# A change to a kernel

A Trainium2 kernel in raw Bass for eight cores. Each change is traced through the code before it is run; then its result is given, and at the end why.

## The inputs

From the reference program:

~~~python
D_MODEL = 2048
BATCH = 8
SEQ = 2048
DEPTH = 1
HEAD_DIM = 128
N_HEADS_SB = 8
N_HEADS_FOX = 8
D_SB = N_HEADS_SB * HEAD_DIM
D_FOX = N_HEADS_FOX * HEAD_DIM
D_FF = -(-8 * D_MODEL // (3 * 256)) * 256
Q_BLOCK = 128
RMS_EPS = 1e-6
SPLIT_SIZES = (D_SB, D_SB, D_SB, D_FOX, D_FOX, D_FOX, N_HEADS_FOX, D_MODEL, D_MODEL)
SPLIT_POINTS = (D_SB, 2 * D_SB, 3 * D_SB,
                3 * D_SB + D_FOX, 3 * D_SB + 2 * D_FOX, 3 * D_SB + 3 * D_FOX,
                3 * D_SB + 3 * D_FOX + N_HEADS_FOX,
                3 * D_SB + 3 * D_FOX + N_HEADS_FOX + D_MODEL)
D_IN = 3 * D_SB + 3 * D_FOX + N_HEADS_FOX + 2 * D_MODEL
kernel_name = "hybrid_stickbreak_forgetting_gated_block"
def setup_inputs(seed: int = 0) -> dict:
    key = jax.random.key(seed)
    ks = jax.random.split(key, 14)
    f32 = jnp.float32
    def dense(k, fan_in, fan_out):
        return jax.random.normal(k, (DEPTH, fan_in, fan_out), f32) * (fan_in ** -0.5)
    def gain(k):
        return 1.0 + 0.02 * jax.random.normal(k, (DEPTH, D_MODEL), f32)
    return {
        "x": jax.random.normal(ks[0], (BATCH, SEQ, D_MODEL), f32),
        "norm_mix_pre": gain(ks[1]),
        "norm_mix_post": gain(ks[2]),
        "w_in": dense(ks[3], D_MODEL, D_IN),
        "b_forget": 3.0 + 0.1 * jax.random.normal(ks[4], (DEPTH, N_HEADS_FOX), f32),
        "w_branch_sb": dense(ks[5], D_SB, D_MODEL),
        "w_branch_fox": dense(ks[6], D_FOX, D_MODEL),
        "w_out": dense(ks[7], D_MODEL, D_MODEL),
        "norm_ffn_pre": gain(ks[8]),
        "norm_ffn_post": gain(ks[9]),
        "w_ffn_gate": dense(ks[10], D_MODEL, D_FF),
        "w_ffn_up": dense(ks[11], D_MODEL, D_FF),
        "w_ffn_down": dense(ks[12], D_FF, D_MODEL),
    }
~~~

## The kernel

This version passes the check below. Parts that the changes do not touch are left out, as marked.

~~~python
import itertools
import numpy as np
import ml_dtypes
from contextlib import ExitStack
import concourse.bass as bass
import concourse.mybir as mybir
from concourse.bass_utils import run_bass_kernel_spmd
F32 = mybir.dt.float32
BF16 = mybir.dt.bfloat16
AF = mybir.ActivationFunctionType
ALU = mybir.AluOpType
D = 2048
S = 2048
NH = 8
DH = 128
DFF = 5632
DIN = 10248
KC = D // 128
FC = DFF // 128
NB = S // 128
NCH = S // 512
EPS = 1e-6
# ... lines 23 to 28 left out
class Res:
    __slots__ = ("name", "w", "rs")
    def __init__(self, name):
        self.name = name
        self.w = None
        self.rs = {}
# ... lines 35 to 39 left out
class Eng:
    def __init__(self, kb, name):
        self.kb = kb
# ... lines 43 to 48 left out
    def wait(self, ev):
# ... lines 50 to 52 left out
        self.prog.append(("w", sem, val))
        self.waited[sem] = val
    def tick(self):
        if self.count >= EPOCH:
            self.sem = self.kb.new_sem("e_" + self.name)
            self.own_sems.add(self.sem)
# ... lines 59 to 61 left out
    def replay(self, eng):
        for it in self.prog:
            if it[0] == "w":
                eng.wait_ge(it[1], it[2])
            else:
                _, calls, sem, inc = it
# ... lines 68 to 74 left out
class KB:
# ... lines 76 to 84 left out
    def new_sem(self, name):
        self.nsem += 1
        return self.stack.enter_context(self.nc.semaphore(f"{name}_{self.nsem}"))
# ... lines 88 to 110 left out
    def op(self, E, meth, kw, reads=(), writes=()):
        return self.group(E, [(meth, kw)], reads, writes)
    def group(self, E, calls, reads=(), writes=()):
        for ev in self._deps(reads, writes):
            if E is self.pe and ev[0] in E.own_sems:
                continue
            E.wait(ev)
        ev = E.tick()
        E.prog.append(("o", list(calls), ev[0], 1))
        self._commit(ev, reads, writes)
        return ev
    def dma(self, Q, ds, out, in_, reads=(), writes=(), gate=()):
        for r in gate:
            if r.w is not None:
                Q.wait(r.w)
        return self.dma_multi(Q, ds, [(out, in_)], reads, writes)
    def turn(self, Q, ds, out, in_, reads=(), writes=()):
        return self.dma_multi(Q, ds, [(out, in_)], reads, writes, "dma_start_transpose")
    def dma_multi(self, Q, ds, pairs, reads=(), writes=(), meth="dma_start"):
        for ev in self._deps(reads, writes):
            Q.wait(ev)
        Q.prog.append(("o", [(meth, dict(out=o, in_=i)) for o, i in pairs], ds.sem, 16))
        ds.count += 16 * len(pairs)
        ev = (ds.sem, ds.count)
        self._commit(ev, reads, writes)
        return ev
class Alloc:
# ... lines 138 to 149 left out
        for it in self.live:
# ... lines 151 to 153 left out
    def kill(self, res):
        keep = []
        for it in self.live:
            (self.dead if it[2] is res else keep).append(it)
        self.live = keep
# ... lines 159 to 177 left out
class Filler:
    def __init__(self, items, total):
        self.items = list(items)
        self.n = len(self.items)
        self.total = max(1.0, float(total))
        self.done = 0.0
        self.out = 0
    def tick(self, w=1.0):
        self.done += w
        want = min(self.n, int(self.n * self.done / self.total + 1e-6))
        while self.out < want:
            self.items[self.out]()
            self.out += 1
    def burst(self, k):
        while k > 0 and self.out < self.n:
            self.items[self.out]()
            self.out += 1
            k -= 1
    def flush(self):
        self.burst(self.n)
class Slot:
    def __init__(self, kb, name, shape, dtype, dma=False):
# ... lines 200 to 202 left out
        self.ds = kb.dsem(name) if dma else None
        self.kb = kb
# ... lines 205 to 207 left out
        kb = self.kb
        kb.al.n += 1
        return kb.nc.alloc_sbuf_tensor_at(f"{self.name}_v{kb.al.n}", shape, dtype, offset=self.off)
def build_nc(debug=None, upto=99):
    nc = bass.Bass("TRN2", target_bir_lowering=False)
    G = {}
    G["xT"] = nc.dram_tensor("xT", [D, S], F32, kind="ExternalInput").ap()
    G["xq"] = nc.dram_tensor("xq", [NCH, 128, KC, 512], F32, kind="ExternalInput").ap()
    G["wqkv_t"] = nc.dram_tensor("wqkv_t", [48, 128, KC, 128], F32, kind="ExternalInput").ap()
    G["wf_t"] = nc.dram_tensor("wf_t", [128, KC, 8], F32, kind="ExternalInput").ap()
    G["wg_t"] = nc.dram_tensor("wg_t", [32, 128, KC, 128], F32, kind="ExternalInput").ap()
    G["wb_t"] = nc.dram_tensor("wb_t", [KC, 128, 2 * NH, 128], F32, kind="ExternalInput").ap()
    G["wo_t"] = nc.dram_tensor("wo_t", [KC, 128, KC, 128], F32, kind="ExternalInput").ap()
    G["wgu_s"] = nc.dram_tensor("wgu_s", [FC // 2, 2, 128, 4096], F32, kind="ExternalInput").ap()
    G["wfd_t"] = nc.dram_tensor("wfd_t", [KC, 128, FC, 128], F32, kind="ExternalInput").ap()
    G["gains_d"] = nc.dram_tensor("gains", [128, 4 * KC], F32, kind="ExternalInput").ap()
    G["bf_d"] = nc.dram_tensor("bfg", [128, 128], F32, kind="ExternalInput").ap()
    G["cbf_d"] = nc.dram_tensor("cbf", [128, 4 * 128], BF16, kind="ExternalInput").ap()
    G["cf_d"] = nc.dram_tensor("cf32", [128, 2 * 128], F32, kind="ExternalInput").ap()
    G["outT"] = nc.dram_tensor("outT", [D, S], F32, kind="ExternalOutput").ap()
    G["OTs"] = nc.dram_tensor("OTs", [2 * NH, DH, S], BF16).ap()
    G["mixs"] = nc.dram_tensor("mixs", [D, S], F32).ap()
    G["hs"] = nc.dram_tensor("hs", [D, S], F32).ap()
    G["wob"] = nc.dram_tensor("wob", [KC, 128, KC, 128], BF16).ap()
    G["fd"] = nc.dram_tensor("fd", [12, 7, 128, 1024], BF16).ap()
    G["ad"] = nc.dram_tensor("ad", [FC, 128, S], BF16).ap()
    G["ffs"] = nc.dram_tensor("ffs", [D, S], F32).ap()
    G["dbg"] = None
    if debug is not None:
        G["dbg"] = {k: nc.dram_tensor("dbg_" + k, shp, dt, kind="ExternalOutput").ap()
                    for k, (shp, dt) in debug.items()}
    with ExitStack() as top:
        arena = top.enter_context(nc.sbuf_tensor("arena", [128, 212736], mybir.dt.uint8))
        kb = KB(nc, top)
        kb.al = Alloc(nc)
        banks = []
# ... lines 244 to 251 left out
        with nc.Block() as block:
            @block.sync
            def _(e):
                kb.sp.replay(e)
            @block.tensor
            def _(e):
                kb.pe.replay(e)
            @block.scalar
            def _(e):
                kb.act.replay(e)
            @block.vector
            def _(e):
                kb.dve.replay(e)
            @block.gpsimd
            def _(e):
                kb.pool.replay(e)
    return nc
def _emit(nc, kb, banks, pairs, G, upto):
    PE, ACT, DVE, POOL, SP = kb.pe, kb.act, kb.dve, kb.pool, kb.sp
    al = kb.al
# ... lines 272 to 276 left out
    OTs, mixs, hs, ffs, dbg = G["OTs"], G["mixs"], G["hs"], G["ffs"], G["dbg"]
    final_events = []
    cbf = Slot(kb, "cbf", [128, 4 * 128], BF16, dma=True)
    cf = Slot(kb, "cf", [128, 2 * 128], F32, dma=True)
    gains = Slot(kb, "gains", [128, 4 * KC], F32, dma=True)
# ... lines 282 to 286 left out
    ones_bf = cbf.t[:, 0:128]
# ... lines 288 to 292 left out
    TH = 1024
    rstd2 = Slot(kb, "rstd2", [128, TH], F32)
# ... lines 295 to 298 left out
    for r_ in uR:
# ... lines 300 to 302 left out
    def finish():
        last = {}
        for sem, val in final_events:
            last[sem] = max(val, last.get(sem, 0))
        for ev in last.items():
            SP.wait(ev)
    def rstd_from_banks(bank_ids, dst_t, dst_r, col0, tmp):
        for i, bi in enumerate(bank_ids):
            bt, br = banks[bi]
            sl = slice(col0 + i * 512, col0 + (i + 1) * 512)
            kb.op(DVE, "tensor_scalar", dict(out=tmp.t[:, 0:512], in0=bt[:, :], scalar1=1.0 / D, scalar2=EPS,
                                             op0=ALU.mult, op1=ALU.add), writes=[br, tmp.r])
            kb.op(ACT, "activation", dict(out=tmp.t[:, 0:512], in_=tmp.t[:, 0:512], func=AF.Ln), writes=[tmp.r])
            kb.op(ACT, "activation", dict(out=dst_t[:, sl], in_=tmp.t[:, 0:512], func=AF.Exp, scale=-0.5),
                  reads=[tmp.r], writes=[dst_r])
# ... lines 318 to 322 left out
    NW = 6
# ... lines 324 to 329 left out
    def take():
        b_ = ring[cnt["r"] % 3]
        cnt["r"] += 1
        return b_
    def ptake():
        b_ = pring[cnt["p"] % 2]
        cnt["p"] += 1
        return b_
    def load_w(upto_n, after=()):
        while cnt["w"] < min(len(wseq), upto_n):
# ... lines 340 to 342 left out
            dst = wbf[n % NW]
            kb.dma(POOL, dst.ds, dst.t[:, :, :], wqkv_t[kind * 24 + j * 8 + i], writes=[dst.r], gate=after)
    def mk_qkv(par):
        sets = []
# ... lines 347 to 357 left out
    def evict(E, dst_ap, dst_r, bank, scale=None):
        bt, br_ = bank
        if E is ACT:
            kw = dict(out=dst_ap, in_=bt, func=AF.Copy)
# ... lines 362 to 369 left out
    def proj_tile(n, tc, E):
        kind, i, j = wseq[n]
        w = wbf[n % NW]
        dst = qkv[i % 2][kind][j]
        st_ = {}
        def half(hf_):
            def f():
                if hf_ == 0:
                    st_["b"] = ptake()
                bt, br_ = st_["b"]
                ks = range(8 * hf_, 8 * hf_ + 8)
                kb.group(PE, [("matmul", dict(out=bt[:, :], lhsT=w.t[:, k, :],
                                              rhs=uT.t[:, k, tc * 512:(tc + 1) * 512],
                                              start=(k == 0), stop=(k == KC - 1))) for k in ks],
                         reads=[w.r, uR[tc]], writes=[br_])
                if hf_ == 1:
                    evict(E, dst.t[:, tc * 512:(tc + 1) * 512], dst.c[tc], (bt[:, :], br_), SCALE if j == 0 else None)
            return f
        def vhalf(hf_):
            def f():
                if hf_ == 0:
                    st_["b"] = ptake()
                bt, br_ = st_["b"]
                for a in (2 * hf_, 2 * hf_ + 1):
                    t0 = tc * 512 + a * 128
                    kb.group(PE, [("matmul", dict(out=bt[:, a * 128:(a + 1) * 128], lhsT=uT.t[:, k, t0:t0 + 128],
                                                  rhs=w.t[:, k, :], start=(k == 0), stop=(k == KC - 1)))
                                  for k in range(KC)],
                             reads=[w.r, uR[tc]], writes=[br_])
                if hf_ == 1:
                    evict(E, dst.t[:, 4 * tc:4 * tc + 4, 0:128], dst.c[tc], (bt.rearrange("p (a b) -> p a b", a=4), br_))
# ... lines 401 to 415 left out
    def norm_sq(tc, j):
        bt, br = banks[6 + tc % 2]
# ... lines 418 to 467 left out
    load_w(2, after=[xs[2].r])
    load_w(4, after=[xs[7].r])
# ... lines 470 to 482 left out
    load_w(6, after=[xs[1].r])
# ... lines 484 to 501 left out
    NKE, NWT = 6, 11
    Wb = [Slot(kb, f"W{i}", [128, 512], BF16) for i in range(4)]
    WT = [Slot(kb, f"WT{i}", [128, 4, 128], BF16, dma=True) for i in range(NWT)]
    be = [Slot(kb, f"be{i}", [128, 512], BF16) for i in range(NKE)]
# ... lines 506 to 514 left out
    for qb in range(NB):
        hi = (qb + 1) * 128
        n = hi
        while hi > 0:
            lo = max(0, hi - 512)
# ... lines 520 to 524 left out
    def sb_A(g, par, qb, n, lo, hi):
        qT, kT, V = qkv[par][0]
        w = hi - lo
        b_, k_, i_, w_, wt = be[g % NKE], ke[g % NKE], In[0], Wb[g % 4], WT[g % NWT]
# ... lines 529 to 534 left out
        kb.group(PE, calls, reads=[qT.c[qb // 4], cbf.r] + kT.c[lo // 512:(hi - 1) // 512 + 1], writes=[zr])
# ... lines 536 to 539 left out
    def sb_S(g, qb, n, lo, hi):
        w = hi - lo
        b_, k_, i_, w_, wt = be[g % NKE], ke[g % NKE], In[0], Wb[g % 4], WT[g % NWT]
# ... lines 543 to 549 left out
    def sb_B(g, hh, par, qb, n, lo, hi):
# ... lines 551 to 554 left out
        nb = (hi - lo) // 128
# ... lines 556 to 569 left out
    def acc(j):
        bt, br_ = banks[6 + j // 2]
# ... lines 572 to 581 left out
        kb.group(PE, calls, reads=[kT.c[b // 4], qT.c[c], cbf.r], writes=[rz])
# ... lines 583 to 596 left out
        kb.group(PE, calls, reads=[V.c[b // 4], p.r], writes=brs)
# ... lines 598 to 624 left out
    def tiles(ns, tcs, then=None):
        out = []
        for n in ns:
            kind, _, j = wseq[n]
# ... lines 629 to 652 left out
    def at(off, name, shape, dtype, dma=False):
        al.top = off
        end = off + int(np.prod(shape[1:])) * (2 if dtype == BF16 else 4)
        for o, e, r in al.live:
            assert not (o < end and off < e), (name, r.name)
        return Slot(kb, name, shape, dtype, dma=dma)
    def gate_tile(w, tc, bi):
        bt, br_ = banks[bi]
        def half(hf_):
            def f():
                kb.group(PE, [("matmul", dict(out=bt[:, :], lhsT=w.t[:, k, :], rhs=uT.t[:, k, tc * 512:(tc + 1) * 512],
                                              start=(k == 0), stop=(k == KC - 1)))
                              for k in range(8 * hf_, 8 * hf_ + 8)], reads=[w.r, uR[tc]], writes=[br_])
            return f
        return [half(0), half(1)]
    def load_A(c):
        for j, src in ((0, wg_t[c]), (1, wg_t[KC + c]), (2, wb_t[c])):
            dst = wg[c % 2][j]
# ... lines 671 to 676 left out
    for i in range(NH):
# ... lines 678 to 681 left out
        fl = Filler(items, 2 * 22)
        fl2 = Filler(late, 2 * 18)
        for t0 in range(0, NU, GR):
# ... lines 685 to 691 left out
            if i == NH - 1 and t0 in (12, 16, 20, 28):
                a_ = {12: 0, 16: 3, 20: 8, 28: 11}[t0]
# ... lines 694 to 729 left out
    for sl in [OT1] + wg[0] + wg[1]:
# ... lines 731 to 735 left out
    NQ = S // 512
    mix_res = [[Res(f"mix{c}_{q}") for q in range(NQ)] for c in range(KC)]
    h_res = [[Res(f"h{c}_{q}") for q in range(NQ)] for c in range(KC)]
    ff_res = [[Res(f"ff{c}_{q}") for q in range(NQ)] for c in range(KC)]
    a_res = [[Res(f"a{f}_{q}") for q in range(NQ)] for f in range(FC)]
    ad = G["ad"]
    wgu_s = G["wgu_s"]
# ... lines 743 to 745 left out
    def at(off_kb, name, shape, dtype, dma=False):
        return at_b(base + int(off_kb * 1024), name, shape, dtype, dma=dma)
    def drop(*slots):
        for s_ in slots:
            al.kill(s_.r)
    stores = {}
    def st2(sl, kind="p"):
        if (sl.name, kind) not in stores:
            stores[(sl.name, kind)] = kb.dsem("st_" + kind + sl.name)
        return stores[(sl.name, kind)]
    def stat_mm(bi, sq_ap, sq_res, c):
        sb_t, sb_r = banks[bi]
        kb.op(PE, "matmul", dict(out=sb_t[:, :], lhsT=ones_bf, rhs=sq_ap, start=(c == 0), stop=(c == KC - 1)),
              reads=[sq_res, cbf.r], writes=[sb_r])
# ... lines 760 to 765 left out
        for r_ in rr:
            al.register(merged.off, merged.off + KC * TH * 2, r_)
    WO = 156.75
    named = {}
    def sat(off, name, shape, dtype):
        sl = at(off, name, shape, dtype)
        if name not in named:
            named[name] = kb.dsem(name)
        sl.ds = named[name]
# ... lines 775 to 783 left out
        return (OT1, EARLY_H.index(hh)) if hh in EARLY_H else (OT2, LATE_H.index(hh))
    def load_OT(hf, tile):
        heads_ = EARLY_H if tile is OT1 else LATE_H
        for a_ in range(0, len(heads_), len(heads_) // 2):
# ... lines 788 to 791 left out
    nb = {"a": 0, "w": 0}
    def P5(hf, filler):
        for c in range(KC):
            wgs, wgf, wb = wg[c % 2]
            first = hf == 0 and c == 0
# ... lines 797 to 803 left out
            def gates(tc):
                q = 2 * hf + tc
                tsl = slice(q * 512, (q + 1) * 512)
# ... lines 807 to 847 left out
    def load_wo(c):
        dst = wo[nb["w"] % 3]
        nb["w"] += 1
        kb.dma(SP, dst.ds, dst.t[:, :, :], wob[c], reads=[wob_r], writes=[dst.r])
    def WOUT(hf, filler, bset):
        pend = []
# ... lines 854 to 856 left out
        for c in range(KC):
            w = wo[(w0 + c) % 3]
            parts = [range(0, 12), range(12, 16)] if c == 0 else [range(0, 16)]
            bb = [banks[bset[(n + tc) % len(bset)]] for tc in range(2)]
            for ks in parts:
                for tc in range(2):
                    bt, br_ = bb[tc]
# ... lines 864 to 869 left out
            for tc in range(2):
                bt, br_ = bb[tc]
# ... lines 872 to 885 left out
    def hpass_items(hf, sbank0, xh, mh, sqh):
        jobs = [(c, tc) for c in range(KC) for tc in range(2)]
        NJ = len(jobs)
# ... lines 889 to 892 left out
        def load(n):
            if n < NJ:
                c, tc, q, tsl = where(n)
# ... lines 896 to 898 left out
        def make(n):
            c, tc, q, tsl = where(n)
            xx, mm = xh[n % len(xh)], mh[n % len(mh)]
            kb.op(DVE, "scalar_tensor_tensor", dict(out=mm.t[:, :], in0=mm.t[:, :], scalar=gains.t[:, KC + c:KC + c + 1],
                                                    in1=rstdm.t[:, tc * 512:(tc + 1) * 512], op0=ALU.mult, op1=ALU.mult),
                  reads=[gains.r, rstdm.r], writes=[mm.r])
            kb.op(POOL, "tensor_tensor", dict(out=mm.t[:, :], in0=mm.t[:, :], in1=xx.t[:, :], op=ALU.add),
                  reads=[xx.r], writes=[mm.r])
            kb.dma(POOL, st2(mm), hs[c * 128:(c + 1) * 128, tsl], mm.t[:, :], reads=[mm.r], writes=[h_res[c][q]])
        def square(n):
            mm, qq = mh[n % len(mh)], sqh[n % len(sqh)]
            kb.op(ACT, "activation", dict(out=qq.t[:, :], in_=mm.t[:, :], func=AF.Square), reads=[mm.r], writes=[qq.r])
        def stat(n):
            c, tc, q, tsl = where(n)
            qq = sqh[n % len(sqh)]
            stat_mm(sbank0 + tc, qq.t[:, :], qq.r, c)
        def item(n):
            def f():
                if n == 0:
                    load(0)
                    load(1)
                load(n + 2)
                if n < NJ:
                    make(n)
                if 1 <= n <= NJ:
                    square(n - 1)
                if 3 <= n:
                    stat(n - 3)
            return f
        def fin():
            rstd_from_banks([sbank0, sbank0 + 1], rstd2.t, rstd2.r, 0, tmpH[0])
        return [item(n) for n in range(NJ + 3)] + [fin]
    tmpH = [tmpB]
    FORM_B = {1: 0, 5: 1, 2: 2, 3: 3, 4: 4, 6: 5, 7: 6}
    def u2_items(hf, Ft, FR, hb):
        def load(k):
            if k < 8:
                for i, sl in enumerate(hb[k % len(hb)]):
                    r = k + 8 * i
                    kb.dma(SP, sl.ds, sl.t[:, :], hs[r * 128:(r + 1) * 128, hf * TH:(hf + 1) * TH],
                           reads=[h_res[r][2 * hf], h_res[r][2 * hf + 1]], writes=[sl.r])
        def mk(k):
            def f():
                if len(hb) > 1:
                    load(k + 1)
                pr = hb[k % len(hb)]
                for i, sl in enumerate(pr):
                    r = k + 8 * i
                    kb.op(DVE, "scalar_tensor_tensor",
                          dict(out=sl.t[:, :], in0=sl.t[:, :], scalar=gains.t[:, 2 * KC + r:2 * KC + r + 1],
                               in1=rstd2.t[:, :], op0=ALU.mult, op1=ALU.mult),
                          reads=[gains.r, rstd2.r], writes=[sl.r])
                B11, B12 = pr[0].t[:, 0:512], pr[0].t[:, 512:1024]
                B21, B22 = pr[1].t[:, 0:512], pr[1].t[:, 512:1024]
                rr = [pr[0].r, pr[1].r]
                for p, a_, b_, op in ((1, B11, B22, ALU.add), (5, B22, None, None), (2, B11, None, None),
                                      (3, B12, B22, ALU.subtract), (4, B21, B11, ALU.subtract),
                                      (6, B11, B12, ALU.add), (7, B21, B22, ALU.add)):
                    dst = Ft.t[:, FORM_B[p], k, :]
                    if b_ is None:
                        kb.op(ACT, "activation", dict(out=dst, in_=a_, func=AF.Copy), reads=rr, writes=[FR[FORM_B[p]]])
                    else:
                        kb.op(DVE, "tensor_tensor", dict(out=dst, in0=a_, in1=b_, op=op), reads=rr,
                              writes=[FR[FORM_B[p]]])
                if len(hb) == 1:
                    load(k + 1)
            return f
        return [lambda: load(0)] + [mk(k) for k in range(8)]
    def mkF(off, name):
        Ft = at(off, name, [128, 7, 8, 512], BF16)
        FR = [Res(f"{name}_{p}") for p in range(7)]
        for i, r_ in enumerate(FR):
            al.register(Ft.off + 8192 * i, Ft.off + 8192 * (i + 1), r_)
        return Ft, FR
    nofill = Filler([], 1)
    N0 = 12
    FORM_A = {1: (0, 3, ALU.add), 5: (0, 1, ALU.add), 2: (2, 3, ALU.add), 3: (0, None, None), 4: (3, None, None),
# ... lines 976 to 1013 stand in the diff
    load_wo(0)
    load_wo(1)
    load_wo(2)
    load_OT(1, OT1)
    load_OT(1, OT2)
    WOUT(0, nofill, [0, 1, 2, 3])
    drop(*wo)
    xh = [sat(WO + 2 * i, f"xh{i}", [128, 512], F32) for i in range(4)]
    mh = [sat(WO + 8 + 2 * i, f"mh{i}", [128, 512], F32) for i in range(2)]
    mh += [sat(WO + 20 + 2 * i, f"mh{2 + i}", [128, 512], F32) for i in range(3)]
    sqh = [at(WO + 26 + i, f"sqh{i}", [128, 512], BF16) for i in range(3)]
    fl = Filler(hpass_items(0, 6, xh, mh, sqh), 28)
    P5(1, fl)
    fl.flush()
    drop(*xh, *mh, *sqh)
    wo = mk_wo()
    nb["w"] = 0
    load_wo(0)
    load_wo(1)
    load_wo(2)
    al.kill(uT.r)
    for r_ in uR:
        al.kill(r_)
    drop(OT1, OT2, *s1, *s2, m1, m2)
    for w_ in wg:
        drop(*w_)
    hb = [[at(108 + 8 * i + 4 * j, f"hb{i}{j}", [128, TH], F32, dma=True) for j in range(2)] for i in range(2)]
    F = [mkF(0, "F0"), None]
    MAT = FC // 2
# ... lines 1043 to 1045 left out
    def mk_dring():
        out = [at(92 + 2 * i, f"formd{i}", [128, 8, 128], BF16) for i in range(8)]
        for sl, ds in zip(out, dring_ds):
            sl.ds = ds
# ... lines 1050 to 1052 left out
    segs = [[(m, i, (0,)) for i in range(N0) for m in range(2)],
            [(m, i, (0, 1)) for i in range(N0, MAT) for m in range(2)],
            [(m, i, (1,)) for i in range(N0) for m in range(2)]]
    sets = []
    steps = []
    seg_end = []
    for si, seg in enumerate(segs):
        s0 = len(sets)
        sets += seg
        if si == 1:
            steps += [(s_, p) for s_ in range(s0, len(sets)) for p in ORDER]
        else:
            steps += [(s0, p) for p in (5, 2, 1)]
            for s_ in range(s0, len(sets)):
                nx = [(s_ + 1, p) for p in (5, 2, 1)] if s_ + 1 < len(sets) else []
                steps += [(s_, 3), (s_, 4)] + nx[0:1] + [(s_, 6)] + nx[1:2] + [(s_, 7)] + nx[2:3]
        seg_end.append(len(steps))
    nS = [len(segs[0]), len(segs[0]) + len(segs[1])]
    is_d = [m == 1 and i < N0 for m, i, _ in sets]
    slot_of = [(s_ - nS[0]) % 2 if nS[0] <= s_ < nS[1] else 0 for s_ in range(len(sets))]
    staged = [s_ for s_ in range(len(sets)) if not is_d[s_]]
    prodS = [(s_, p) for s_ in staged for p in PORD]
    prodD = [(s_, p) for s_ in range(len(sets)) if is_d[s_] for p in PORD]
    use_at = {sp: n for n, sp in enumerate(steps)}
    ready = [10 ** 9] * len(sets)
    nxt = {s_: next((x for x in staged if x > s_ and slot_of[x] == slot_of[s_]), None) for s_ in staged}
    freeS, freeD = list(range(10)), list(range(8))
    held = {}
    npr = [0, 0]
    def load_stage(s_, now):
        m, i, hs_ = sets[s_]
        sl = stage[slot_of[s_]]
        kb.dma(SP, sl.ds, sl.t[:, :, :].rearrange("p a b -> p (a b)"), wgu_s[i, m], writes=[sl.r])
        ready[s_] = now + (4 if len(hs_) == 2 else 7)
    def produce(now, most):
        while npr[1] < len(prodD):
            s_, p = prodD[npr[1]]
            if not freeD or use_at[(s_, p)] > now + 16 or (s_ > nS[0] and now < dring_from[0]):
                break
            npr[1] += 1
            j = freeD.pop(0)
# ... lines 1094 to 1100 stand in the diff
            due = use_at[(s_, p)] <= now + 2
            if not due and (not freeS or now < ready[s_] or k_ >= most or use_at[(s_, p)] > now + 15):
                return
            npr[0] += 1
            j = freeS.pop(0)
            sl, dst = stage[slot_of[s_]], formw[j]
            held[(s_, p)] = (dst, j)
            a_, b_, op = FORM_A[p]
            o = dst.t[:, :, :].rearrange("p a b -> p (a b)")
            if b_ is None:
                kb.op(ACT, "activation", dict(out=o, in_=sl.t[:, a_, :], func=AF.Copy), reads=[sl.r], writes=[dst.r])
            else:
                k_ += 1
                kb.op(DVE, "tensor_tensor", dict(out=o, in0=sl.t[:, a_, :], in1=sl.t[:, b_, :], op=op),
                      reads=[sl.r], writes=[dst.r])
            if p == PORD[-1]:
                if s_ == nS[1] - 1:
                    drop(stage[1])
                    dring[:] = mk_dring()
                    dring_from[0] = now
                if nxt[s_] is not None:
                    load_stage(nxt[s_], now)
    dring_from = [10 ** 9]
# ... lines 1124 to 1126 left out
    fl = Filler(u2_items(0, F[0][0], F[0][1], hb) + pre_items, KC - 1)
    WOUT(1, fl, [0, 1, 2, 3])
    fl.flush()
    al.kill(merged.r)
    for rr in mgR:
        for r_ in rr:
            al.kill(r_)
    drop(*wo, *hb[0], *hb[1], *mixst, *sqm, tmpB)
    sg = [at(164 + 2 * i, f"sg{i}", [128, 512], F32) for i in range(4)] + [None] * 4
    hb1 = [[at(172 + 4 * j, f"hbx{j}", [128, TH], F32, dma=True) for j in range(2)]]
    snap = [[at(180 + 6 * h + 2 * j, f"sn{h}_{j}", [128, 512], F32) for j in range(3)] for h in range(2)]
# ... lines 1138 to 1143 left out
    def evict_gu(s_, p, h):
        m, i, hs_ = sets[s_]
        par = (s_ % 2) if len(hs_) == 1 else h
        bi = par
        P, R, X = banks[0 + bi], banks[2 + bi], banks[4 + (h if len(hs_) == 2 else 0)]
        sn = snap[par]
        if p in (5, 2, 1):
            src = {5: P, 2: R, 1: X}[p]
            dst = sn[{1: 0, 2: 1, 5: 2}[p]]
            kb.op(ACT, "activation", dict(out=dst.t[:, :], in_=src[0][:, :], func=AF.Copy), writes=[src[1], dst.r])
            if p == 1:
                for j in (1, 2):
                    kb.op(POOL, "tensor_tensor", dict(out=sn[0].t[:, :], in0=sn[0].t[:, :], in1=sn[j].t[:, :],
# ... lines 1157 to 1159 left out
        src = {3: P, 4: R, 6: P, 7: R}[p]
        g = sg[4 * h + cidx]
        if m == 0:
            if p in (3, 4):
                kb.op(ACT, "activation", dict(out=g.t[:, :], in_=src[0][:, :], func=AF.Silu), writes=[src[1], g.r])
            else:
                kb.op(DVE, "tensor_tensor", dict(out=g.t[:, :], in0=src[0][:, :], in1=sn[0].t[:, :], op=ALU.add),
                      reads=[sn[0].r], writes=[src[1], g.r])
# ... lines 1168 to 1171 left out
        if p in (3, 4):
            kb.op(DVE, "tensor_tensor", dict(out=ao.t[:, :], in0=src[0][:, :], in1=g.t[:, :], op=ALU.mult),
                  reads=[g.r], writes=[src[1], ao.r])
        else:
            tp = sn[2 if p == 6 else 1]
            kb.op(DVE, "tensor_tensor", dict(out=tp.t[:, :], in0=src[0][:, :], in1=sn[0].t[:, :], op=ALU.add),
                  reads=[sn[0].r], writes=[src[1], tp.r])
            kb.op(DVE, "tensor_tensor", dict(out=ao.t[:, :], in0=tp.t[:, :], in1=g.t[:, :], op=ALU.mult),
# ... lines 1180 to 1182 left out
        kb.dma(SP, ao.ds, ad[f, :, q * 512:(q + 1) * 512], ao.t[:, :], reads=[ao.r], writes=[a_res[f][q]])
    def gu_step(n):
        s_, p = steps[n]
        m, i, hs_ = sets[s_]
        w, j = held.pop((s_, p))
        for h in hs_:
            par = (s_ % 2) if len(hs_) == 1 else h
            P, R, X = banks[0 + par], banks[2 + par], banks[4 + (h if len(hs_) == 2 else 0)]
            bt, br_ = {5: P, 3: P, 6: P, 2: R, 4: R, 7: R, 1: X}[p]
            Ft, FR = F[h]
            fi = FORM_B[p]
            kb.group(PE, [("matmul", dict(out=bt[:, :], lhsT=w.t[:, k, :], rhs=Ft.t[:, fi, k, :],
                                          start=(p in (5, 2, 1) and k == 0), stop=(k == 7),
                                          skip_group_check=(p in (3, 4, 6, 7)))) for k in range(8)],
                     reads=[w.r, FR[fi]], writes=[br_])
            evict_gu(s_, p, h)
        (freeD if is_d[s_] else freeS).append(j)
        if n == seg_end[0] - 1:
            drop(*dring)
            stage[1] = at(92, "stage1", [128, 4, 1024], F32, dma=True)
            load_stage(nS[0] + 1, n)
        produce(n, 2 if len(hs_) == 2 else 1)
    hp1 = hpass_items(1, 6, xh, mh, sqh)
    nA = seg_end[0]
    fl = Filler(hp1, int(nA * 0.55))
    fl2 = None
    for n in range(nA):
        gu_step(n)
        if fl.out < fl.n:
            fl.tick()
        else:
            if fl2 is None:
                drop(*xh, *mh, *sqh, tmpH[0])
                F[1] = mkF(108, "F1")
                fl2 = Filler(u2_items(1, F[1][0], F[1][1], hb1), nA - n - 6)
            fl2.tick()
    fl2.flush()
    drop(*hb1[0])
    for i in range(4):
        sg[4 + i] = at(172 + 2 * i, f"sg{4 + i}", [128, 512], F32)
    for n in range(seg_end[0], seg_end[1]):
        gu_step(n)
    al.kill(F[0][0].r)
    for r_ in F[0][1]:
# ... lines 1227 to 1233 stand in the diff
    def load_a(hf, gi):
        sl = asl[(11 * hf + gi) % NSL]
        kb.dma(SP, sl.ds, sl.t[:, :, :], ad[4 * gi:4 * gi + 4, :, hf * TH:(hf + 1) * TH].rearrange("f p t -> p f t"),
               reads=[a_res[4 * gi + i][2 * hf + j] for i in range(4) for j in range(2)], writes=[sl.r])
    for n in range(seg_end[1], seg_end[2]):
        gu_step(n)
        j = n - seg_end[1]
        if j in (40, 64):
# ... lines 1242 to 1303 stand in the diff
                final_events.append(ev)
                load(n + LA)
# ... lines 1306 to 1334 stand in the diff
        return b_
    ALLG = range(11)
    for hf in range(2):
# ... lines 1338 to 1344 stand in the diff
            fl = nofill
        for c in range(hold_c):
            n = KC * hf + c
            wdc = wd[n % 3]
            if c < 2:
                if c == 0:
# ... lines 1351 to 1364 stand in the diff
            fl.tick()
        if hf == 0:
# ... lines 1367 to 1407 stand in the diff
    s = np.arange(128)[None, :]
    cb = np.concatenate([
        np.ones((128, 128)),
        np.where(s >= j, NEG, 0.0),
        np.where(j > s, NEG, 0.0),
        np.eye(128),
    ], axis=1).astype(ml_dtypes.bfloat16)
    cfm = np.concatenate([(j <= s).astype(np.float32), np.ones((128, 128), np.float32)], axis=1)
    return np.ascontiguousarray(cb), np.ascontiguousarray(cfm)
def make_in_maps(inputs, cores):
    cb, cfm = _consts()
    g = np.stack([np.asarray(inputs[k], np.float32)[0] for k in
                  ("norm_mix_pre", "norm_mix_post", "norm_ffn_pre", "norm_ffn_post")])
    gains = np.ascontiguousarray(g.reshape(4, KC, 128).transpose(2, 0, 1).reshape(128, 4 * KC))
    bfg = np.ascontiguousarray(np.broadcast_to(
        np.tile(np.asarray(inputs["b_forget"], np.float32)[0], NB)[None, :], (128, 128)))
    def tiles(w):
        w = np.asarray(w, np.float32)
        K_, N_ = w.shape
        return np.ascontiguousarray(w.reshape(K_ // 128, 128, N_ // 128, 128).transpose(2, 1, 0, 3))
    def quads(w):
        K_, N_ = w.shape
        t = w.reshape(2, K_ // 256, 128, N_ // 256, 2, 128).transpose(3, 2, 4, 0, 1, 5)
# ... lines 1431 to 1434 left out
    shared = {
# ... lines 1436 to 1440 left out
        "wgu_s": np.ascontiguousarray(np.stack([quads(np.asarray(inputs["w_ffn_gate"], np.float32)[0]),
                                                quads(np.asarray(inputs["w_ffn_up"], np.float32)[0])], axis=1)),
        "wfd_t": tiles(np.asarray(inputs["w_ffn_down"], np.float32)[0]),
        "gains": gains, "bfg": bfg, "cbf": cb, "cf32": cfm,
# ... lines 1445 to 1447 left out
    for b in cores:
# ... lines 1449 to 1451 left out
        maps.append(m)
# ... lines 1453 to 1459 left out
~~~

## The check

Each version is built for the chip and then run in the instruction-level simulator with its race detector on. The run must end, and the outputs must be finite and agree with the reference within bounds. A version can fail by a data race, a semaphore race, a deadlock, NaN or inf, wrong values, a read of memory that it has not written, or a refusal by the build. The simulator fills memory that was never written with NaN and refuses most reads of bytes that still belong to an earlier tile. The race detector takes semaphore waits and drains, with what follows from them, as order. Queue order serves between TensorE's matmuls and transposes, except in the row-tile case below; on another engine it does not order a compute instruction's write after an earlier compute instruction's read, whatever the distance. It also counts as data races, when nothing orders them, two engines on one PSUM bank and 32-partition quadrant, reads included; two matmuls from different row tiles of one tiling mode into one bank and quadrant; and two Pool instructions in which different Q7 cores both read or both write the same 16 partitions, the cores being counted from each operand's start partition. A wait on an engine's compute instruction covers its earlier compute instructions. Most reads of SBUF or PSUM bytes last written under another tensor's name are refused, padding included.

## Change 1, to the kernel above

~~~diff
--- before.py
+++ after.py
@@ -976,38 +976,30 @@
               6: (2, 0, ALU.subtract), 7: (1, 3, ALU.subtract)}
     PORD = (5, 2, 6, 1, 3, 4, 7)
     fd = G["fd"]
-    fd_res = [[Res(f"fd{i}_{j}") for j in range(2)] for i in range(N0)]
-    ps = [at(WO + 20 * i, f"ps{i}", [128, 4, 512], F32, dma=True) for i in range(2)]
-    pf = at(WO + 28, "pf", [128, 7, 512], BF16, dma=True)
+    fd_res = [[Res(f"fd{i}_{j}") for j in range(7)] for i in range(N0)]
+    ps = at(WO + 20, "ps", [128, 4, 1024], F32, dma=True)
+    pf = [at(WO + 2 * i, f"pf{i}", [128, 1024], BF16, dma=True) for i in range(6)]
     def pre_load(j):
-        if j < 2 * N0:
-            i, hv = j // 2, j % 2
-            kb.dma(SP, ps[j % 2].ds, ps[j % 2].t[:, :, :],
-                   wgu_s[i, 1].rearrange("p (a b) -> p a b", a=4)[:, :, hv * 512:(hv + 1) * 512], writes=[ps[j % 2].r])
+        if j < N0:
+            kb.dma(SP, ps.ds, ps.t[:, :, :].rearrange("p a b -> p (a b)"), wgu_s[j, 1], writes=[ps.r])
     def pre_make(j):
-        def f():
-            i, hv = j // 2, j % 2
-            if j == 0:
-                pre_load(0)
-            pre_load(j + 1)
-            src = ps[j % 2]
-            for x, p in enumerate(PORD):
-                a_, b_, op = FORM_A[p]
-                o = pf.t[:, x, :]
-                if b_ is None:
-                    kb.op(ACT, "activation", dict(out=o, in_=src.t[:, a_, :], func=AF.Copy), reads=[src.r],
-                          writes=[pf.r])
-                else:
-                    kb.op(DVE, "tensor_tensor", dict(out=o, in0=src.t[:, a_, :], in1=src.t[:, b_, :], op=op),
-                          reads=[src.r], writes=[pf.r])
-            kb.dma(SP, pf.ds, fd[i, :, :, hv * 512:(hv + 1) * 512].rearrange("x p b -> p x b"), pf.t[:, :, :],
-                   reads=[pf.r], writes=[fd_res[i][hv]])
-        return f
+        for x, p in enumerate(PORD):
+            a_, b_, op = FORM_A[p]
+            dst = pf[(7 * j + x) % 6]
+            if b_ is None:
+                kb.op(ACT, "activation", dict(out=dst.t[:, :], in_=ps.t[:, a_, :], func=AF.Copy), reads=[ps.r],
+                      writes=[dst.r])
+            else:
+                kb.op(DVE, "tensor_tensor", dict(out=dst.t[:, :], in0=ps.t[:, a_, :], in1=ps.t[:, b_, :], op=op),
+                      reads=[ps.r], writes=[dst.r])
+            kb.dma(SP, dst.ds, fd[j, x], dst.t[:, :], reads=[dst.r], writes=[fd_res[j][x]])
+        pre_load(j + 1)
     load_OT(0, OT2)
-    fl = Filler([pre_make(j) for j in range(2 * N0)], 29)
+    pre_load(0)
+    fl = Filler([(lambda j: (lambda: pre_make(j // 2) if j % 2 == 1 else None))(j) for j in range(2 * N0)], 2 * N0)
     P5(0, fl)
     fl.flush()
-    drop(*ps, pf)
+    drop(ps, *pf)
     wo = mk_wo()
     mixst = [at(WO + 29.5 + 2 * i, f"mixst{i}", [128, 512], F32, dma=True) for i in range(3)]
     sqm = [at(WO + 35.5 + i, f"sqm{i}", [128, 512], BF16) for i in range(2)]
@@ -1094,7 +1086,7 @@
             dst = dring[j]
             held[(s_, p)] = (dst, j)
             kb.dma(SP, dst.ds, dst.t[:, :, :].rearrange("p a b -> p (a b)"), fd[sets[s_][1], PORD.index(p)],
-                   reads=fd_res[sets[s_][1]], writes=[dst.r])
+                   reads=[fd_res[sets[s_][1]][PORD.index(p)]], writes=[dst.r])
         k_ = 0
         while npr[0] < len(prodS):
             s_, p = prodS[npr[0]]
@@ -1227,7 +1219,11 @@
         al.kill(r_)
     wd = [at(11 * i, f"wd{i}", [128, FC, 128], BF16, dma=True) for i in range(2)]
     NSL = 17
-    asl = [at(22 + 8 * i, f"as{i}", [128, 4, TH], BF16, dma=True) for i in range(4)] + [None] * (NSL - 4)
+    F1_ORDER = (5, 2, 1, 3, 4, 6, 7)
+    a_off = [22 + 8 * i for i in range(4)] + [108 + 8 * FORM_B[p] for p in F1_ORDER] + [56 + 8 * i for i in range(6)]
+    asl = [at(a_off[i], f"as{i}", [128, 4, TH], BF16, dma=True) for i in range(4)] + [None] * (NSL - 4)
+    def mk_as(i):
+        asl[i] = at(a_off[i], f"as{i}", [128, 4, TH], BF16, dma=True)
     def load_wd(n, c):
         dst = wd[n % 3]
         kb.dma(POOL, dst.ds, dst.t[:, :, :], wfd_t[c], writes=[dst.r])
@@ -1242,62 +1238,64 @@
             load_wd(j // 64, j // 64)
         if j in (88, 104, 120, 136):
             load_a(0, (j - 88) // 16)
-    al.kill(F[1][0].r)
-    for r_ in F[1][1]:
-        al.kill(r_)
+        s_, p = steps[n]
+        if j == 0:
+            al.kill(F[1][0].r)
+        if s_ == len(sets) - 1:
+            al.kill(F[1][1][FORM_B[p]])
+            i = 4 + F1_ORDER.index(p)
+            mk_as(i)
+            load_a(0, i)
     drop(stage[0], *dring, *formw, *sg, *snap[0], *snap[1], *aout)
-    for i in range(4, NSL):
-        asl[i] = at(22 + 8 * i, f"as{i}", [128, 4, TH], BF16, dma=True)
-    wd.append(at(158, "wd2", [128, FC, 128], BF16, dma=True))
-    ffst = [at(169 + 2 * i, f"ffst{i}", [128, 512], F32, dma=True) for i in range(2)]
-    sqf = [at(173 + i, f"sqf{i}", [128, 512], BF16) for i in range(2)]
-    fll = [at(175 + 2 * i, f"fl{i}", [128, 512], F32, dma=True) for i in range(5)]
-    hll = [at(185 + 2 * i, f"hl{i}", [128, 512], F32, dma=True) for i in range(5)]
+    for i in range(11, NSL):
+        mk_as(i)
+    wd.append(at(164, "wd2", [128, FC, 128], BF16, dma=True))
+    ffst = [at(175 + 2 * i, f"ffst{i}", [128, 512], F32, dma=True) for i in range(2)]
+    sqf = [at(179 + i, f"sqf{i}", [128, 512], BF16) for i in range(2)]
+    fll = [at(181 + 2 * i, f"fl{i}", [128, 512], F32, dma=True) for i in range(5)]
+    hll = [at(104 + 2 * i if i < 2 else 187 + 2 * i, f"hl{i}", [128, 512], F32, dma=True) for i in range(5)]
     rstd3 = rstdm
     load_wd(2, 2)
-    for gi in range(4, 11):
-        load_a(0, gi)
     for gi in range(0, 6):
         load_a(1, gi)
-    def final_items(hf, jobs, ff_sb=None):
+    def final_items(jobs, tail):
         NJ = len(jobs)
         LA = len(hll) - 1
-        n0 = nb["f"]
-        nb["f"] += NJ
+        n0, h0 = nb["f"], nb["h"]
+        nb["h"] += NJ
+        if not tail or jobs[0][1] == 2:
+            nb["f"] += NJ
         def load(n):
             if n < NJ:
-                c, tc = jobs[n]
-                q = 2 * hf + tc
-                tsl = slice(q * 512, (q + 1) * 512)
-                hh_ = hll[(n0 + n) % len(hll)]
-                kb.dma(SP, hh_.ds, hh_.t[:, :], hs[c * 128:(c + 1) * 128, tsl], reads=[h_res[c][q]], writes=[hh_.r])
-                if ff_sb is None:
+                c, q, lo, w = jobs[n]
+                tsl = slice(q * 512 + lo, q * 512 + lo + w)
+                hh_ = hll[(h0 + n) % len(hll)]
+                kb.dma(SP, hh_.ds, hh_.t[:, 0:w], hs[c * 128:(c + 1) * 128, tsl], reads=[h_res[c][q]], writes=[hh_.r])
+                if q < 3:
                     ff_ = fll[(n0 + n) % len(fll)]
-                    kb.dma(SP, ff_.ds, ff_.t[:, :], ffs[c * 128:(c + 1) * 128, tsl], reads=[ff_res[c][q]],
+                    kb.dma(SP, ff_.ds, ff_.t[:, 0:w], ffs[c * 128:(c + 1) * 128, tsl], reads=[ff_res[c][q]],
                            writes=[ff_.r])
         def start():
             for n in range(LA):
                 load(n)
         def mk(n):
             def f():
-                c, tc = jobs[n]
-                q = 2 * hf + tc
-                tsl = slice(q * 512, (q + 1) * 512)
-                hh_ = hll[(n0 + n) % len(hll)]
-                if ff_sb is None:
+                c, q, lo, w = jobs[n]
+                tsl = slice(q * 512 + lo, q * 512 + lo + w)
+                hh_ = hll[(h0 + n) % len(hll)]
+                if q < 3:
                     ff_ = fll[(n0 + n) % len(fll)]
-                    ft, fr = ff_.t[:, :], ff_.r
+                    ft, fr = ff_.t[:, 0:w], ff_.r
                 else:
-                    ft, fr = ff_sb[0].t[:, c, :], ff_sb[1][c]
-                kb.op(DVE, "scalar_tensor_tensor", dict(out=ft, in0=ft, scalar=gains.t[:, 3 * KC + c:3 * KC + c + 1],
-                                                        in1=rstd3.t[:, tc * 512:(tc + 1) * 512], op0=ALU.mult,
-                                                        op1=ALU.mult),
-                      reads=[gains.r, rstd3.r], writes=[fr])
-                kb.op(POOL if n % 2 == 0 or hf == 0 else DVE, "tensor_tensor",
-                      dict(out=ft, in0=ft, in1=hh_.t[:, :], op=ALU.add), reads=[hh_.r], writes=[fr])
-                if hf == 0:
+                    ft, fr = ffb.t[:, c, lo:lo + w], ffR[c][lo // 256]
+                col = (q % 2) * 512 + lo
+                kb.op(DVE, "tensor_tensor", dict(out=ft, in0=ft, in1=rstd3.t[:, col:col + w], op=ALU.mult),
+                      reads=[rstd3.r], writes=[fr])
+                kb.op(DVE if tail else POOL, "tensor_tensor", dict(out=ft, in0=ft, in1=hh_.t[:, 0:w], op=ALU.add),
+                      reads=[hh_.r], writes=[fr])
+                if not tail:
                     ev = kb.dma(POOL, st2(ff_), outT[c * 128:(c + 1) * 128, tsl], ft, reads=[fr])
-                elif ff_sb is None:
+                elif q < 3:
                     ev = kb.dma(ACT, st2(ff_, "a"), outT[c * 128:(c + 1) * 128, tsl], ft, reads=[fr])
                 else:
                     ev = kb.dma(ACT, st_out, outT[c * 128:(c + 1) * 128, tsl], ft, reads=[fr])
@@ -1306,29 +1304,36 @@
             return f
         return start, [mk(n) for n in range(NJ)]
     st_out = kb.dsem("st_out")
-    nb.update(f=0, d=0, m=0)
-    def down_mm(hf, wdc, bt, br_, tc, gis, last):
+    nb.update(f=0, h=0, d=0, m=0)
+    def down_mm(hf, wdc, bt, br_, tc, gis, lo=0, w=512):
         for gi in gis:
             sl = asl[(11 * hf + gi) % NSL]
-            kb.group(PE, [("matmul", dict(out=bt[:, :], lhsT=wdc.t[:, 4 * gi + j, :],
-                                          rhs=sl.t[:, j, tc * 512:(tc + 1) * 512],
+            kb.group(PE, [("matmul", dict(out=bt[:, 0:w], lhsT=wdc.t[:, 4 * gi + j, :],
+                                          rhs=sl.t[:, j, tc * 512 + lo:tc * 512 + lo + w],
                                           start=(gi + j == 0), stop=(gi == 10 and j == 3))) for j in range(4)],
                      reads=[wdc.r, sl.r], writes=[br_])
     pend = []
-    def down_ev(hf, c, tc, bt, br_):
+    def stat_w(bi, sf, c, lo, w):
+        sb_t, sb_r = banks[bi]
+        first, last = (hold_c if w < 512 else 0), (hold_c - 1 if bi == 7 and hold_c < KC and w == 512 else KC - 1)
+        kb.op(PE, "matmul", dict(out=sb_t[:, lo:lo + w], lhsT=ones_bf, rhs=sf.t[:, 0:w], start=(c == first),
+                                 stop=(c == last)), reads=[sf.r, cbf.r], writes=[sb_r])
+    def down_ev(hf, c, tc, bt, br_, lo=0, w=512):
         fs, sf = ffst[nb["m"] % 2], sqf[nb["m"] % 2]
         nb["m"] += 1
         q = 2 * hf + tc
+        kw = dict(in_=bt[:, 0:w], func=AF.Copy, scale=gains.t[:, 3 * KC + c:3 * KC + c + 1])
         if q == 3:
-            kb.op(ACT, "activation", dict(out=ffb.t[:, c, :], in_=bt[:, :], func=AF.Copy), writes=[br_, ffR[c]])
+            kb.op(ACT, "activation", dict(out=ffb.t[:, c, lo:lo + w], **kw), reads=[gains.r],
+                  writes=[br_] + ffR[c][lo // 256:(lo + w) // 256])
         else:
-            kb.op(ACT, "activation", dict(out=fs.t[:, :], in_=bt[:, :], func=AF.Copy), writes=[br_, fs.r])
+            kb.op(ACT, "activation", dict(out=fs.t[:, :], **kw), reads=[gains.r], writes=[br_, fs.r])
             kb.dma(ACT, fs.ds, ffs[c * 128:(c + 1) * 128, q * 512:(q + 1) * 512], fs.t[:, :],
                    reads=[fs.r], writes=[ff_res[c][q]])
-        kb.op(ACT, "activation", dict(out=sf.t[:, :], in_=bt[:, :], func=AF.Square), writes=[br_, sf.r])
+        kb.op(ACT, "activation", dict(out=sf.t[:, 0:w], in_=bt[:, 0:w], func=AF.Square), writes=[br_, sf.r])
         if pend:
-            stat_mm(*pend.pop(0))
-        pend.append((6 + tc, sf.t[:, :], sf.r, c))
+            stat_w(*pend.pop(0))
+        pend.append((6 + tc if w == 512 else 6 - lo // 256, sf, c, lo, w))
     def bank():
         b_ = banks[nb["d"] % 6]
         nb["d"] += 1
@@ -1338,7 +1343,7 @@
         early = {0: 4, 1: 6}[hf]
         hold_c = KC - 3 if hf == 1 else KC
         if hf == 1:
-            fin_s, fin_i = final_items(0, [(c, tc) for c in range(KC) for tc in range(2)])
+            fin_s, fin_i = final_items([(c, tc, 0, 512) for c in range(KC) for tc in range(2)], False)
             fl = Filler(fin_i, 11)
             fin_s()
         else:
@@ -1351,14 +1356,14 @@
                     bb = [[bank(), bank()] for _ in range(2)]
                     for c2 in range(2):
                         for tc in range(2):
-                            down_mm(hf, wd[(n + c2) % 3], *bb[c2][tc], tc, range(0, early), False)
+                            down_mm(hf, wd[(n + c2) % 3], *bb[c2][tc], tc, range(0, early))
                 for tc in range(2):
-                    down_mm(hf, wdc, *bb[c][tc], tc, range(early, 11), False)
+                    down_mm(hf, wdc, *bb[c][tc], tc, range(early, 11))
                     down_ev(hf, c, tc, *bb[c][tc])
             else:
                 b2 = [bank(), bank()]
                 for tc in range(2):
-                    down_mm(hf, wdc, *b2[tc], tc, ALLG, False)
+                    down_mm(hf, wdc, *b2[tc], tc, ALLG)
                     down_ev(hf, c, tc, *b2[tc])
             if n + 3 < 2 * KC:
                 load_wd(n + 3, (n + 3) % KC)
@@ -1367,41 +1372,62 @@
             for gi in range(6, 11):
                 load_a(1, gi)
             drop(*asl[5:11])
-            ffb = at(22 + 40, "ffb", [128, KC, 512], F32)
-            ffR = [Res(f"ffb{c}") for c in range(KC)]
-            for r_ in ffR:
+            ffb = at(124, "ffb", [128, KC, 512], F32)
+            ffR = [[Res(f"ffb{c}_{j}") for j in range(2)] for c in range(KC)]
+            for r_ in sum(ffR, []):
                 al.register(ffb.off, ffb.off + KC * 2048, r_)
             while pend:
-                stat_mm(*pend.pop(0))
+                stat_w(*pend.pop(0))
             rstd_from_banks([6, 7], rstd3.t, rstd3.r, 0, rstd2)
     fl.flush()
-    fll += [at(94 + 2 * i, f"flx{i}", [128, 512], F32, dma=True) for i in range(4)]
-    hll += [at(102 + 2 * i, f"hlx{i}", [128, 512], F32, dma=True) for i in range(4)]
-    fin_s, fin_i = None, []
-    for tc in range(2):
+    fll += [at(156 + 2 * i, f"flx{i}", [128, 512], F32, dma=True) for i in range(4)]
+    hll += [at(108 + 2 * i, f"hlx{i}", [128, 512], F32, dma=True) for i in range(4)]
+    f0, i0 = final_items([(c_, 2, 0, 512) for c_ in range(KC)], True)
+    f0()
+    subs = [(0, 0, 512), (1, 0, 256), (1, 256, 256)]
+    work = []
+    def step(k):
+        while k > 0 and work:
+            work.pop(0)()
+            k -= 1
+    def rstd_part(bi, lo, w, col):
+        bt, br = banks[bi]
+        kb.op(DVE, "tensor_scalar", dict(out=rstd2.t[:, 0:w], in0=bt[:, lo:lo + w], scalar1=1.0 / D, scalar2=EPS,
+                                         op0=ALU.mult, op1=ALU.add), writes=[br, rstd2.r])
+        if w < 512:
+            b2, r2 = banks[6 - lo // 256]
+            kb.op(DVE, "scalar_tensor_tensor", dict(out=rstd2.t[:, 0:w], in0=b2[:, lo:lo + w], scalar=1.0 / D,
+                                                    in1=rstd2.t[:, 0:w], op0=ALU.mult, op1=ALU.add),
+                  writes=[r2, rstd2.r])
+        kb.op(ACT, "activation", dict(out=rstd2.t[:, 0:w], in_=rstd2.t[:, 0:w], func=AF.Ln), writes=[rstd2.r])
+        kb.op(ACT, "activation", dict(out=rstd3.t[:, col:col + w], in_=rstd2.t[:, 0:w], func=AF.Exp, scale=-0.5),
+              reads=[rstd2.r], writes=[rstd3.r])
+    for si, (tc, lo, w) in enumerate(subs):
         for c in range(hold_c, KC):
-            b_ = bank()
-            down_mm(1, wd[(KC + c) % 3], b_[0], b_[1], tc, ALLG, False)
-            if tc == 1 and c == hold_c:
+            b_ = banks[nb["d"] % 5]
+            nb["d"] += 1
+            down_mm(1, wd[(KC + c) % 3], b_[0], b_[1], tc, ALLG, lo, w)
+            if si > 0 and c == hold_c:
                 while pend:
-                    stat_mm(*pend.pop(0))
-                rstd_from_banks([6], rstd3.t, rstd3.r, 0, rstd2)
-                fin_s, fin_i = final_items(1, [(c_, 0) for c_ in range(KC)])
-                fin_s()
-                fin_i = iter(fin_i)
-            down_ev(1, c, tc, *b_)
-            if tc == 1:
-                for it in itertools.islice(fin_i, 5):
-                    it()
-    for it in fin_i:
-        it()
+                    stat_w(*pend.pop(0))
+                rstd_part(6 + subs[si - 1][0], subs[si - 1][1], subs[si - 1][2], (512 * (si - 1), 512)[si - 1 > 0])
+                if si == 1:
+                    work += i0
+                else:
+                    f1, i1 = final_items([(c_, 3, 0, 256) for c_ in range(KC)], True)
+                    work += [f1] + i1
+                    step(1)
+            down_ev(1, c, tc, *b_, lo, w)
+            if si > 0:
+                step(5 if si == 1 else 4)
+    step(99)
     while pend:
-        stat_mm(*pend.pop(0))
-    rstd_from_banks([7], rstd3.t, rstd3.r, 512, rstd2)
-    fin_s, fin_i = final_items(1, [(c_, 1) for c_ in range(KC)], (ffb, ffR))
-    fin_s()
-    for it in fin_i:
-        it()
+        stat_w(*pend.pop(0))
+    rstd_part(7, 256, 256, 768)
+    f1, i1 = final_items([(c_, 3, 256, 256) for c_ in range(KC)], True)
+    f1()
+    work += i1
+    step(99)
     finish()
 def _consts():
     j = np.arange(128)[:, None]
~~~

### Trace

1. Hunks in order.
 - `fd_res` becomes 12x7. `ps` is one [128,4,1024] F32 slot at WO+20, `pf` six 2 KiB slots at WO..WO+12, with one store per form.
 - The `dring` load reads a single `fd_res` entry.
 - `a_off` places the 17 `asl` slots.
 - In the third segment, F1 forms are killed one by one and `asl[4..10]` made and loaded. `wd2`, `ffst`, `sqf`, `fll`, `hll` move.
 - `final_items` takes (c, q, lo, w) jobs, and the gain moves into `down_ev`.
 - `stat_w` replaces `stat_mm`, `ffR` is split in halves, and `ffb`, `flx`, `hlx` move.
 - The tail becomes three sub-blocks, using stat banks 6, 7 and 5 and down banks 0..4.

2. Space for `ps` and `pf`. `ps` takes 16 KiB, WO+20..WO+36; `pf` takes WO..WO+12. In P5(1) `xh` and the first two `mh` sit at WO..WO+12, and only `ps`, `pf` and `wo` are dropped between the two P5 calls, so WO+8..12 is free in P5(0) too. Old `ps1` and `pf` covered WO+20..35. The last KiB, 35..36, lies under `sqm` (35.5..37.5) and `mixst` (29.5..35.5), placed right after P5(0) with only `ps`/`pf` dropped. From 35 to 36 nothing else is therefore live.

3. `pre_make(0)`: x=0..5 use `pf[0..5]`, x=6 uses `pf[0]`. Its write must wait for the first store from `pf[0]`; `kb.dma(... reads=[dst.r])` records that read and `writes=[dst.r]` collects it. The second store on that semaphore follows the wait, so its counts cannot mix. `pre_load(j+1)` has `writes=[ps.r]` and comes after all seven readers. j=5 starts at index 35%6=5; j=11 ends with `pre_load(12)`, a no-op. Items 1,3,..23 call j//2 = 0..11, and `fl.flush()` completes them.

4. Does `fd` keep its layout? The old code wrote [hv*512] halves of form x; the new one writes `fd[j, x]`, a [128,1024] block from `ps.t[:, a_, :]`. The reader takes `fd[i, PORD.index(p)]` and waits on `fd_res[i][PORD.index(p)]`, the same index x. Agreed.

5. F1 reuse. The last segment interleaves (s-1,3),(s-1,4),(s,5),(s-1,6),(s,2),(s-1,7),(s,1), then (s,3),(s,4),(s,6),(s,7). Could a killed form still be read by set s-1? Form 5 of set s-1 was used before (s-1,3), and (s-1,6) reads `FORM_B[6]`=5, not 1. Each form's last use is the last set's step, and the kill follows `gu_step(n)`. The order 5,2,1,3,4,6,7 matches `F1_ORDER`, giving asl4=116, asl5=124, asl6=108, asl7=132, asl8=140, asl9=148, asl10=156. `F[1][0].r` is killed at j=0, before any `at`, so the live assert sees only the other forms' 8 KiB ranges. The PE readers reach the new slot through the killed `FR` in the dead list; Alloc's body is left out, but its dead list is what `kill` feeds.

6. `load_a(0, 4..10)` reads f=16..43 at q=0,1. Those were stored in segments 0 and 1, before segment 2, and the loads wait through `a_res`. The waits all name earlier-emitted events, so SP's queue cannot close a cycle.

7. After the segment: asl11..16 at 56..104, inside the dropped stage0/formw/dring area; hl0, hl1 at 104..108, inside dropped dring; wd2 164..175; ffst 175..179; sqf 179..181; fll 181..191; hl2..4 at 191..197. Is 197 KiB beyond the arena? The slots seen are cbf 1024, cf 1024, gains 256, rstd2 4096, plus rstdm (1024 columns, 4096) and a bias slot of 512 by its DRAM shape: 11008. 11008 + 197*1024 = 201728 + 11008 = 212736, the arena size exactly. Lines 282 to 298 are left out, so `base` is inferred, but the equality is tight and not over.

8. Half 1 slots: (11+gi)%17 gives 11..16, then 0..4. `drop(*asl[5:11])` frees 124..164 and 108..116, keeping asl4 at 116..124, which gi=10 needs. `ffb` takes 124..156, flx 156..164, hlx 108..116. No overlap.

9. Rings in `final_items`. The first call uses h0=0, five slots, LA=4, and is flushed before the lists grow. Then `nb["h"]`=32, `nb["f"]`=32, nine slots, LA=8: `load(n+8)` targets the slot of item n-1, already consumed. `f0()` runs before the tail and loads c=0..7 at q=2, stored in the c<13 loop. c=13 is loaded from item 5, in sub-block 1, after sub-block 0 stored it.

10. Work queue: 5+5+5 = 15 of i0. In sub-block 2, [f1]+i1 is appended and `step(1)` runs item 16. Then f1 loads, with h0=48. i1 reads `ffR[c][0]` for every c; c=13..15 at lo=0 was written in sub-block 1. The last half runs after `rstd_part(7, 256, 256, 768)`, and its column 768 equals (3%2)*512+256.

11. Statistics. Bank 7 sums c=0..12 with stop at 12. Bank 6 at w=512 sums 0..15, stop at 15. At si=1, c=13, pend is drained and `rstd_part(6,0,512,0)` reads bank 6; only then does `stat_w(6, .., lo=0, w=256)` start it anew, its write following the DVE access by `writes=[br,...]`. At si=2, bank 6 [0:256] is added to bank 7 [0:256] into column 512. Bank 5 [256:512] starts at c=13. Would a `first_mm` in bank 5 wipe another group? The PSUM page says a start clears the whole bank's bits, but `nb["d"] % 5` keeps down sums in banks 0..4, and bank 5's earlier sums were evicted. Each (bank, c) pair has one start and one stop.

12. Operands. `scalar_tensor_tensor` has one PSUM tensor, in0, and in1 in SBUF, within the one-PSUM-input rule. The ACT Copy with `scale=gains.t[...]` is a [128,1] fp32 pointer, which the ScalarE page allows beside a PSUM input. The square reads unscaled `bt`, so the mean is over raw ff, and gain*ff*rstd + h is the same product.

13. `sqf` alternates with pend depth one; its slot is rewritten only after the statistic matmul, which reads `sf.r`. `wd` for c=13..15 is n=29..31, slots 2,0,1, loaded at n=26..28 and never replaced. The four extra DMA semaphores cannot be totalled from the printed lines.

14. Weighing: no fault was met. The riskiest access is `asl[4..10]` written over F1 forms while PE still runs the last set; it is closed by `al.kill(F[1][1][FORM_B[p]])` coming after that form's last `gu_step(n)`. Next come the exact-fit arena and the semaphore total, both resting partly on unseen lines. The forecast is that the version will pass.

Verdict before the run: it passes the check (chance of passing: 85 in 100).

### Result

The version passed the check. It also gave the right result on a Trainium2 chip.

## Why change 1 passed

A near version failed with a semaphore race:

~~~text
SemaphoreRace: DVE (I-40585) waits for semaphore $230 d_st_out_131 >= 16, which can be met by Activation (I-34473) (incremented it to 16) and also by Activation (I-34511) (incremented it to 256): on hardware the wait may pass after either.
~~~

From that version to this one:

~~~diff
--- before.py
+++ after.py
@@ -1288,5 +1288,5 @@
                     ft, fr = ff_.t[:, 0:w], ff_.r
                 else:
-                    ft, fr = ffb.t[:, c, lo:lo + w], ffR[c]
+                    ft, fr = ffb.t[:, c, lo:lo + w], ffR[c][lo // 256]
                 col = (q % 2) * 512 + lo
                 kb.op(DVE, "tensor_tensor", dict(out=ft, in0=ft, in1=rstd3.t[:, col:col + w], op=ALU.mult),
@@ -1325,5 +1325,6 @@
         kw = dict(in_=bt[:, 0:w], func=AF.Copy, scale=gains.t[:, 3 * KC + c:3 * KC + c + 1])
         if q == 3:
-            kb.op(ACT, "activation", dict(out=ffb.t[:, c, lo:lo + w], **kw), reads=[gains.r], writes=[br_, ffR[c]])
+            kb.op(ACT, "activation", dict(out=ffb.t[:, c, lo:lo + w], **kw), reads=[gains.r],
+                  writes=[br_] + ffR[c][lo // 256:(lo + w) // 256])
         else:
             kb.op(ACT, "activation", dict(out=fs.t[:, :], **kw), reads=[gains.r], writes=[br_, fs.r])
@@ -1373,6 +1374,6 @@
             drop(*asl[5:11])
             ffb = at(124, "ffb", [128, KC, 512], F32)
-            ffR = [Res(f"ffb{c}") for c in range(KC)]
-            for r_ in ffR:
+            ffR = [[Res(f"ffb{c}_{j}") for j in range(2)] for c in range(KC)]
+            for r_ in sum(ffR, []):
                 al.register(ffb.off, ffb.off + KC * 2048, r_)
             while pend:
~~~

The riskiest place is the half-column tail. All `ffb` stores share one semaphore, `st_out`, and no store waits for the one before it, so a wait below the full count can be met by increments of other stores that are ordered neither after that wait nor after the increments it counts. The DMA page gives this rule for two DMAs in flight on one semaphore, and the message applies it.

In the near version, `ffR[c]` covered both halves of a column. The sixteen lo=0 stores recorded reads at counts 16 to 256. The later DVE multiply on lo=256 had `writes=[fr]` on the same resource, so it waited on that store's count. The message shows this: DVE waits for `d_st_out_131 >= 16`, which the increment to 16 or the one to 256 can meet. Count 16 belongs to the first `st_out` store, the lo=0 half of c=0, so the waiter is the second-half multiply for c=0.

Here `ffR[c][lo // 256]` gives each half its own resource. The lo=256 operations touch `ffR[c][1]`, which no earlier store has read, so no intermediate wait on `st_out` arises. `down_ev` writes `ffR[c][lo // 256:(lo + w) // 256]`: both halves at w=512, one at w=256. The bytes are disjoint, so nothing is lost. `finish()` takes the maximum per semaphore, and for `st_out` that is 32 stores, count 512.

The trace in hindsight. The forecast was right, but no step examined the risk that the near version exposed. Step 10 mentions `ffR[c][0]` only for who writes it. No step asks what waits on `st_out`, or why the halves need separate resources. Steps 5, 8, 9 and 11 support the slot reuse, rings and banks.

Step 11 is false where it says "Each (bank, c) pair has one start and one stop". Each accumulation group has one: bank 7 at w=512 starts at c=0 and stops at c=12, and c=5 has neither.

Steps 2, 5, 7 and 13 rested partly on left-out lines: what else is live, Alloc's dead list, the arena base (the sum of 212736 bytes recounts correctly), and the semaphore total. The pass settles that this version builds and fits.

To carry over. When a tile is split into parts whose stores share one DMA semaphore, check that the dependency resources are split too, so that work on one part never waits for an intermediate count left by another part's store while increments ordered neither after that wait nor after the increments it counts can also meet it.
